# A change to a kernel

A Trainium2 kernel in raw Bass. Each change is traced through the code before it is run; then its result is given, and at the end why.

## The inputs

From the reference program:

~~~python
D_MODEL = 2048
BATCH = 1
SEQ = 256
DEPTH = 1
CHUNK = 64
EPS = 1e-6
A_HEADS = 8
A_DK = 128
A_DV = 128
A_CONV = 4
A_QK = A_HEADS * A_DK
A_V = A_HEADS * A_DV
B_HEADS = 4
B_DK = 128
B_DV = 256
B_GATE_RANK = 16
B_GATE_NORM = 16.0
B_QK = B_HEADS * B_DK
B_V = B_HEADS * B_DV
N_GROUPS = 4
EXP_PER_GROUP = 8
N_EXPERTS = N_GROUPS * EXP_PER_GROUP
TOPK_IN_GROUP = 2
D_FF_EXPERT = 512
ROW_BLOCK = 128
IN_SPLITS = (A_QK, A_QK, A_V, A_V, A_HEADS, A_HEADS,
             B_QK, B_QK, B_V, B_V, B_GATE_RANK, D_MODEL, D_MODEL)
IN_COLS = 2 * A_QK + 2 * A_V + 2 * A_HEADS + 2 * B_QK + 2 * B_V + B_GATE_RANK + 2 * D_MODEL
kernel_name = "hybrid_gdn_gla_hiermoe_block"
_drawn_inputs = setup_inputs
def setup_inputs(seed: int = 0) -> dict:
    key = jax.random.key(seed)
    ks = jax.random.split(key, 24)
    L, D = DEPTH, D_MODEL
    nrm = jax.random.normal
    dt = jnp.exp(jax.random.uniform(ks[4], (L, A_HEADS)) * (jnp.log(0.1) - jnp.log(0.001)) + jnp.log(0.001))
    return {
        "x": nrm(ks[0], (BATCH, SEQ, D), jnp.float32),
        "norm_mix": 1.0 + 0.01 * nrm(ks[1], (L, D)),
        "w_in": nrm(ks[2], (L, D, IN_COLS)) * D ** -0.5,
        "conv_a": nrm(ks[3], (L, A_CONV, 2 * A_QK + A_V)) * A_CONV ** -0.5,
        "a_log": jnp.log(jax.random.uniform(ks[5], (L, A_HEADS), minval=1.0, maxval=16.0)),
        "dt_bias": dt + jnp.log(-jnp.expm1(-dt)),
        "a_norm": 1.0 + 0.01 * nrm(ks[6], (L, A_DV)),
        "w_gk2": nrm(ks[7], (L, B_GATE_RANK, B_QK)) * B_GATE_RANK ** -0.5,
        "b_gk": 0.1 * nrm(ks[8], (L, B_QK)),
        "b_norm": 1.0 + 0.01 * nrm(ks[9], (L, B_DV)),
        "w_oa": nrm(ks[10], (L, A_V, D)) * A_V ** -0.5,
        "w_ob": nrm(ks[11], (L, B_V, D)) * B_V ** -0.5,
        "w_out": nrm(ks[12], (L, D, D)) * D ** -0.5,
        "norm_ffn": 1.0 + 0.01 * nrm(ks[13], (L, D)),
        "w_rg": nrm(ks[14], (L, D, N_GROUPS)) * D ** -0.5,
        "b_rg": 0.01 * nrm(ks[15], (L, N_GROUPS)),
        "w_re": nrm(ks[16], (L, D, N_GROUPS, EXP_PER_GROUP)) * D ** -0.5,
        "b_re": 0.01 * nrm(ks[17], (L, N_GROUPS, EXP_PER_GROUP)),
        "w1": nrm(ks[18], (L, N_EXPERTS, D, D_FF_EXPERT)) * D ** -0.5,
        "w3": nrm(ks[19], (L, N_EXPERTS, D, D_FF_EXPERT)) * D ** -0.5,
        "w2": nrm(ks[20], (L, N_EXPERTS, D_FF_EXPERT, D)) * D_FF_EXPERT ** -0.5,
        "norm_final": 1.0 + 0.01 * nrm(ks[21], (D,)),
    }
def setup_inputs(seed=0):
    import zlib
    import numpy as np
    out = dict(_drawn_inputs(seed))
    spreads = {}
    factors = {'norm_mix': 3.005,
     'a_norm': 8.0,
     'b_norm': 4.419,
     'norm_ffn': 3.853,
     'b_rg': 64.0,
     'b_re': 39.336,
     'norm_final': 30.522}
    for name, (base, spread) in spreads.items():
        noise = np.random.default_rng([zlib.crc32(name.encode()), seed]).standard_normal(out[name].shape)
        drawn = base * np.exp(spread * noise) if base else spread * noise
        out[name] = __import__('jax').numpy.asarray(drawn.astype(out[name].dtype))
    for name, factor in factors.items():
        out[name] = (out[name] * factor).astype(out[name].dtype)
    return out
~~~

## The kernel

This version passes the check below. Parts that the changes do not touch are left out, as marked.

~~~python
from contextlib import ExitStack
import concourse.bass as bass
from concourse import mybir
F32 = mybir.dt.float32
F32R = mybir.dt.float32r
I32 = mybir.dt.int32
ALU = mybir.AluOpType
ACT = mybir.ActivationFunctionType
AX = mybir.AxisListType
P = 128
D = 2048
SEQ = 256
NM = SEQ // P
KT = D // P
CB = 512
# ... lines 16 to 18 left out
CT = 4
CHUNK = CT * CB
HALF = D // 2
BCH = KT // CT
EPS = 1e-6
A_HEADS, A_D, TAPS = 8, 128, 4
# ... lines 25 to 29 left out
QSCALE = float(A_D) ** -0.5
# ... lines 31 to 52 left out
BLOCKS = ([("gla", i, C_BQ + CB * i) for i in range(6)]
          + [("gdn0", i, c) for i, c in enumerate((C_AQ, C_AK, C_AV, C_AZ))]
          + [("gdn1", i, c + CB) for i, c in enumerate((C_AQ, C_AK, C_AV))]
# ... lines 56 to 62 left out
MS = 2 * CT * CB
# ... lines 64 to 66 left out
GLA_STEPS = (["small", "cw", "smallT", "blrT", "gc", "gkT", "bqT", "bkT", "lv_eye"]
             + [f"lv{b}" for b in LEVELS] + ["kd", "bS", "bo0", "bo1", "obT0", "obT1"])
GDN_STEPS = (["zqT", "zkT", "zvT", "gcb", "ssq", "ktok", "vtok", "khT", "A", "PT", "Y1"]
             + [f"{w}{b}" for b in LEVELS[1:] for w in ("Tt", "Y", "dU") if b > 2 or w != "Tt"]
             + ["u0", "wT", "S", "v1", "oi", "o", "oaT"])
STEPS = GLA_STEPS + [f"{s}.{g}" for g in range(NG) for s in GDN_STEPS]
# ... lines 73 to 79 stand in the diff
     {"gcb": 9, "ssq": 2, "vtok": 1, "khT": 1, "PT": 1, "dU2": 1, "dU4": 1, "dU8": 1, "dU16": 1, "dU32": 1,
      "dU64": 1, "Y1": 1, "o": 3}.items()},
    {f"{k}.1": v for k, v in
     {"gcb": 8, "ssq": 1, "vtok": 1, "khT": 1, "PT": 0, "dU2": 1, "dU4": 1, "dU8": 1, "dU16": 1, "dU32": 1,
# ... lines 84 to 97 left out
def build(nc, x, norm_mix, w_in, conv_a, a_log, dt_bias, a_norm, w_gk2, b_gk, b_norm, w_oa, w_ob, w_out,
# ... lines 99 to 109 left out
    with ExitStack() as ctx:
        semaphores = {}
        def sem(name):
            if name not in semaphores:
                semaphores[name] = ctx.enter_context(nc.semaphore(name))
            return semaphores[name]
# ... lines 116 to 121 left out
        def split_tensor(name, at, size):
# ... lines 123 to 125 left out
        hTh = split_tensor("hT_hi", H0, KT * SEQ).rearrange("p (k t) -> p k t", k=KT)
        H1 = H0 + KT * SEQ
        hTl = split_tensor("hT_lo", H1, KT * SEQ).rearrange("p (k t) -> p k t", k=KT)
# ... lines 129 to 132 left out
        obT = obT_f.rearrange("p (k t) -> p k t", k=A_HEADS)
# ... lines 134 to 138 left out
        w_hi, w_lo = [], []
# ... lines 140 to 160 left out
        cw, at = cut(at, 3 * A_HEADS * TAPS)
# ... lines 162 to 184 left out
        rqk, at = cut(at, 16)
        rms, at = cut(at, 16)
        rmf, at = cut(at, 16)
# ... lines 188 to 222 left out
        T_ = names
# ... lines 224 to 278 left out
        psum = ctx.enter_context(nc.psum_tensor("psum", [P, 8 * CB], F32))
        def bank(i, n=CB):
            return psum[:, i * CB:i * CB + n]
# ... lines 282 to 298 left out
        def full(step):
            i = STEPS.index(step)
            return f"pair{i % 2}_full", i // 2 + 1
        def wait(eng, what):
            eng.wait_ge(sem(what[0]), what[1])
# ... lines 304 to 315 left out
        CHUNKS = CH_MERGE + BCH * NC
        def chunks_before(i):
            return FIRST_BLOCKS * BCH + sum(len(FILL[s]) for s in STEPS[:i])
        class Splitter:
# ... lines 320 to 331 left out
            def before(self, step, most=CHUNKS):
                i = STEPS.index(step)
                end, last = chunks_before(i), chunks_before(i - 1) if i else 0
                self.seen = end
                self.follow(min(end - min(1, end - last), self.x + most))
                if most == CHUNKS:
                    self.evacuate_to(end)
# ... lines 339 to 341 left out
        def _(sp):
# ... lines 343 to 345 left out
            def load(x, src):
                if x >= RING_A:
                    sp.wait_ge(sem("chunk"), x - RING_A + 1)
# ... lines 349 to 388 left out
            wait(sp, ("chunk", CHUNKS))
# ... lines 390 to 393 left out
            for half in range(2):
                for e in range(2):
# ... lines 396 to 399 left out
                    sp.dma_start(ringM[e][:, half * D:(half + 1) * D], w2_v[e, :, half * D:(half + 1) * D])\
                        .then_inc(sem("slotM0" if half else "part_in"), 16)
# ... lines 402 to 425 left out
            for half in range(2):
                for piece, (t0, t1) in enumerate(((0, 2), (2, 4)) if half == 0 else ((0, 2), (2, 3), (3, 4))):
                    for e in range(2):
                        slot, name = last_slot(RING_M + 2 * half + e, piece)
                        sp.dma_start(slot[:, t0 * HALF:t1 * HALF].rearrange("p (t n) -> p t n", t=t1 - t0),
                                     w2_h[2 * (PAIRS - 1) + e, :, t0:t1, half * HALF:(half + 1) * HALF])\
                            .then_inc(sem(f"w2_tail{half + piece - 1}" if piece else name), 16)
# ... lines 433 to 441 left out
        def _(pool):
            links = [0]
            def link(ins):
                links[0] += 1
                ins.then_inc(sem("pool_link"), 1)
                pool.wait_ge(sem("pool_link"), links[0])
# ... lines 448 to 475 left out
            def small(dst, src, name):
# ... lines 477 to 479 left out
            small(w3d[:, :, 2 * A_HEADS:NSM], win_v[:, :, C_LR:C_LR + RANK], "small_in")
            small(convw, conv_a[0], "small_in")
            small(T_["wgk2"][0:RANK, :], w_gk2[0], "small_in")
            small(dtb, dt_bias[0].partition_broadcast(P), "small_in")
            small(alog, a_log[0].partition_broadcast(P), "small_in")
            small(bgk, b_gk[0].rearrange("(h p) -> p h", p=P), "small_in")
            small(anorm, a_norm[0].rearrange("(p a) -> p a", a=1), "small_in")
            small(bnorm, b_norm[0].rearrange("(h p) -> p h", p=P), "small_in")
            small(nffn, norm_ffn[0].rearrange("(p k) -> p k", k=KT), "small_in")
            small(brg, b_rg[0].partition_broadcast(P), "small_in")
            small(bre, b_re[0].rearrange("g e -> (g e)").partition_broadcast(P), "small_in")
# ... lines 491 to 494 left out
            wait(pool, full("bqT"))
            wait(pool, full("bkT"))
            nc.gpsimd.memset(Z1[:, 0:2048], 0.0).then_inc(sem("pool_setup"), 1)
            wait(pool, ("b_ms", 1))
            nc.gpsimd.tensor_tensor(rmf[:, 0:8], rms[:, 0:8], pw[:, 0:8], ALU.pow).then_inc(sem("b_rf"), 1)
            wait(pool, ("attn", len(LEVELS)))
            masks(upper=False)
            for g in range(NG):
# ... lines 503 to 517 left out
                nc.gpsimd.tensor_tensor(rqk, ssqk, pw, ALU.pow).then_inc(sem("rqk"), 1)
# ... lines 519 to 527 left out
                for i, b in list(enumerate(LEVELS))[1:]:
                    if i >= 2:
                        wait(pool, full(f"Y{LEVELS[i - 2]}.{g}"))
                        if i == 2:
                            wait(pool, ("T", g * 6 + 1))
                    dst = T_["gB"] if i % 2 == 0 else T_["L1"]
# ... lines 534 to 543 stand in the diff
            wait(pool, ("zs", 1))
            wr = wsm.rearrange("p (k c) -> p k c", k=KT)
            small(wr[:, :, 0:GROUPS], w_rg[0].rearrange("(k p) g -> p k g", k=KT), "wr_in")
            small(wr[:, :, GROUPS:GROUPS + NE], w_re[0].rearrange("(k p) g e -> p k (g e)", k=KT), "wr_in")
            small(nfft, norm_ffn[0].rearrange("(k p) -> p k", k=KT), "wr_in")
# ... lines 549 to 584 left out
            for k in range(2):
                cs = slice(k * CB, (k + 1) * CB)
                for m in range(NM):
                    pool.wait_ge(sem("xadd"), more_rounds * (8 * PAIRS) + (8 * PAIRS + 2 * k + m + 1))
                    nc.gpsimd.tensor_tensor(xn[:, m, cs], x1[:, m, cs], nfin[:, cs], ALU.mult)\
# ... lines 590 to 595 left out
        def _(act):
            def high(x):
                act.wait_ge(sem(f"raw{x % RING_A}"), 16 * (x // RING_A + 1))
                if x >= NSPLIT:
                    act.wait_ge(sem("chunk"), x - NSPLIT + 1)
                nc.scalar.activation(w_hi[x % NSPLIT], ringA[:, x % RING_A, :], ACT.Copy).then_inc(sem("w_hi"), 1)
            def evac(b):
                which, i, _ = BLOCKS[b]
                act.wait_ge(sem("chunk"), BCH * (b + 1))
                if b == 0:
                    wait(act, ("rstd", 1))
                if which == "gdn1" and i == 0:
                    wait(act, ("obT", 2))
# ... lines 609 to 611 left out
                for m in range(NM):
                    if which in ("gateA", "gateB"):
                        j = nc.scalar.activation(dst[:, m, :], bank(2 * (b % 2) + m), ACT.Tanh,
                                                 scale=rstdh[:, m:m + 1])
                    else:
                        j = nc.scalar.activation(dst[:, m, :], bank(2 * (b % 2) + m), ACT.Copy,
                                                 scale=rstd[:, m:m + 1])
                j.then_inc(sem("z"), 1)
            def result(step):
                sp_.before(step)
                wait(act, full(step))
            def high_tokens(i):
                act.wait_ge(sem("xTp"), i + 1)
                for k in range(2):
                    j = nc.scalar.activation(hTh[:, 2 * i + k, :], bank(i)[:, k * SEQ:(k + 1) * SEQ], ACT.Copy,
                                             scale=nmix[:, 2 * i + k:2 * i + k + 1])
                j.then_inc(sem("hTh"), 1)
# ... lines 629 to 633 left out
            nc.scalar.activation(w_hi[0][:, 0:2 * CB], ringA[:, 0, 0:2 * CB], ACT.Copy).then_inc(sem("first_half"), 1)
            high_tokens(1)
            act.wait_ge(sem("raw0"), 16)
            nc.scalar.activation(w_hi[0][:, 2 * CB:], ringA[:, 0, 2 * CB:], ACT.Copy).then_inc(sem("w_hi"), 1)
# ... lines 638 to 661 left out
            nc.scalar.activation(mh(beta), zs3[:, :, 0:A_HEADS], ACT.Tanh, scale=0.5).then_inc(sem("tbeta"), 1)
            result("blrT")
            nc.scalar.activation(T_["blrT"][0:RANK, :], pair("blrT")[0:RANK, 0:SEQ], ACT.Copy)\
                .then_inc(sem("blrT"), 1)
# ... lines 666 to 671 left out
            sp_.before("gc")
# ... lines 673 to 675 left out
            sp_.before("gkT")
# ... lines 677 to 681 left out
            result("bqT")
            nc.scalar.activation(T_["bqT"], pair("bqT"), ACT.Copy, scale=QSCALE).then_inc(sem("bqT"), 1)
            for i, b in enumerate(LEVELS):
                if i == 0:
                    sp_.before("lv_eye")
# ... lines 687 to 689 left out
                nc.scalar.activation(T_["bE"], T_["bE"], ACT.Exp, scale=1.0 / GATE_NORM).then_inc(sem("bE"), 1)
                if i:
                    sp_.before(f"lv{LEVELS[i - 1]}")
            sp_.before("lv64")
            wait(act, ("edges", 1))
            nc.scalar.activation(T_["bE"], T_["bE"], ACT.Exp, scale=1.0 / GATE_NORM).then_inc(sem("bE"), 1)
            result("kd")
            nc.scalar.activation(T_["kdtok"], pair("kd")[:, 0:512], ACT.Copy).then_inc(sem("kdtok"), 1)
            result("bS")
            nc.scalar.activation(T_["bS"], pair("bS"), ACT.Copy).then_inc(sem("bS"), 1)
            bg = Z1[:, 4 * 1024:6 * 1024]
            nc.scalar.activation(T_["bth"], bg, ACT.Tanh, scale=0.5).then_inc(sem("bth"), 1)
            for i in range(2):
                result(f"bo{i}")
# ... lines 704 to 707 left out
            nc.scalar.activation(T_["bqT"], T_["bo"][:, 0:1024], ACT.Square)
            nc.scalar.activation(T_["bkT"], T_["bo"][:, 1024:2048], ACT.Square).then_inc(sem("b_sq"), 1)
            for g in range(NG):
                s = f".{g}"
                zg = [T_[f"zT{i}"][:, 0:zpad].rearrange("p (h t) -> p h t", h=GH) for i in range(3)]
                Zb = Z0 if g == 0 else Z1
                c = [Zb[:, i * 1024:(i + 1) * 1024] for i in range(3)]
                cwv = cw.rearrange("p (w h k) -> p w h k", w=3, h=A_HEADS)
# ... lines 716 to 722 stand in the diff
                act.wait_ge(sem("zqT"), g + 1)
                act.wait_ge(sem("zvT"), g + 1)
                for i in range(3):
                    for h in range(GH):
                        j = nc.scalar.activation(c[i].rearrange("p (h t) -> p h t", h=GH)[:, h, :],
# ... lines 728 to 744 stand in the diff
                    if i == 0:
                        sp_.before(f"Y{b}" + s)
                    act.wait_ge(sem("Y_half"), g * 6 + i + 1)
                    nc.scalar.activation(T_["Y"][:, 0:512], pair(f"Y{b}" + s)[:, 0:512], ACT.Copy)\
                        .then_inc(sem("Y"), 1)
                    wait(act, full(f"Y{b}" + s))
                    nc.scalar.activation(T_["Y"][:, 512:1024], pair(f"Y{b}" + s)[:, 512:1024], ACT.Copy)\
                        .then_inc(sem("Y"), 1)
                    sp_.before(f"Y{b}" + s)
                    sp_.rest()
                result("u0" + s)
                nc.scalar.activation(T_["T"][:, 0:512], pair("u0" + s)[:, 0:512], ACT.Copy).then_inc(sem("u0"), 1)
                wait(act, full("wT" + s))
                nc.scalar.activation(T_["nwT"], pair("wT" + s)[:, 0:512], ACT.Copy, scale=-1.0)\
                    .then_inc(sem("wT"), 1)
                wait(act, full("S" + s))
                nc.scalar.activation(T_["aS"], pair("S" + s)[:, 0:512], ACT.Copy).then_inc(sem("a_S"), 1)
                wait(act, full("v1" + s))
                nc.scalar.activation(T_["T"][:, 512:1024], pair("v1" + s)[:, 0:512], ACT.Copy).then_inc(sem("v1"), 1)
                nc.scalar.activation(T_["L1"], Zb[:, 3 * 1024:4 * 1024], ACT.Tanh, scale=0.5).then_inc(sem("tz"), 1)
                sp_.before("o" + s)
                wait(act, ("a_o", g + 1))
                nc.scalar.activation(T_["zT1"][:, 0:1024], T_["Y"], ACT.Square).then_inc(sem("a_sq"), 1)
            sp_.before(STEPS[-1])
            sp_.follow(CH_MIX)
            wait(act, ("oaT", NG))
            for i, o in enumerate((oaT_f, obT_f)):
                nc.scalar.activation(o_hi[i], o, ACT.Copy).then_inc(sem("o_hi"), 1)
            def high_columns(j):
                c = MERGE[j][0]
                act.wait_ge(sem("mTp"), j + 1)
                nc.scalar.activation(hTh[:, CT * c:CT * (c + 1), :].rearrange("p k t -> p (k t)"),
                                     psum[:, 6 * CB:8 * CB], ACT.Copy, scale=0.5).then_inc(sem("mTh"), 1)
            for j, (c, a_at, b_at, end) in enumerate(MERGE):
                if c >= PRE:
                    sp_.follow(a_at)
                    act.wait_ge(sem("chunk"), a_at)
                    if j:
                        wait(act, ("merged", j))
                    for m in range(NM):
                        i = nc.scalar.activation(tb[:, m, :], bank(m), ACT.Tanh, scale=rstdh[:, m:m + 1])
# ... lines 786 to 791 left out
            for c in range(NC):
                sp_.follow(min(CH_MERGE + BCH * (c + 1) + 1, CHUNKS))
                for m in range(NM):
# ... lines 795 to 797 left out
                    nc.scalar.activation(sqs, x1[:, m, c * CB:(c + 1) * CB], ACT.Square,
# ... lines 799 to 810 left out
            def h2_piece(b):
                for m in range(NM):
                    nc.scalar.activation(h2[:, m, 4 * b:4 * b + 4, :],
                                         x1[:, m, :].rearrange("p (c k) -> p k c", k=KT)[:, 4 * b:4 * b + 4, :],
                                         ACT.Copy, scale=rstd2[:, m:m + 1]).then_inc(sem("h2"), 1)
# ... lines 816 to 830 left out
            def gate_and_transpose(n):
                act.wait_ge(sem("slotM_free"), n * PER_PAIR + RING_M + 4)
                nc.scalar.activation(hid, bank(0), ACT.Tanh, scale=0.5).then_inc(sem("hth"), 1)
# ... lines 834 to 880 left out
        def _(dve):
            links = [0]
            def link(ins):
                links[0] += 1
                ins.then_inc(sem("dve_link"), 1)
                dve.wait_ge(sem("dve_link"), links[0])
            tt = nc.vector.tensor_tensor
            ts = nc.vector.tensor_scalar
            stt = nc.vector.scalar_tensor_tensor
            def low(x):
                dve.wait_ge(sem("w_hi"), x + 1)
                tt(w_lo[x % RING_A], ringA[:, x % RING_A, :], w_hi[x % NSPLIT].bitcast(F32), ALU.subtract)\
                    .then_inc(sem("w_lo"), 1)
            def result(step):
                sp_.before(step)
                wait(dve, full(step))
            def low_tokens(i):
                dve.wait_ge(sem("hTh"), i + 1)
# ... lines 899 to 901 left out
                j.then_inc(sem("hTl"), 1)
            dve.wait_ge(sem("nmix_in"), 16)
            low_tokens(0)
            dve.wait_ge(sem("first_half"), 1)
            tt(w_lo[0][:, 0:2 * CB], ringA[:, 0, 0:2 * CB], w_hi[0][:, 0:2 * CB].bitcast(F32), ALU.subtract)\
                .then_inc(sem("first_half"), 1)
            low_tokens(1)
            dve.wait_ge(sem("w_hi"), 1)
            tt(w_lo[0][:, 2 * CB:], ringA[:, 0, 2 * CB:], w_hi[0][:, 2 * CB:].bitcast(F32), ALU.subtract)\
                .then_inc(sem("w_lo"), 1)
# ... lines 912 to 923 left out
            nc.vector.tensor_copy(cw, pair("cw")[:, 0:96]).then_inc(sem("cw"), 1)
# ... lines 925 to 927 left out
            stt(na, xa, -1.0, xa, ALU.mult, ALU.min).then_inc(sem("gate_cols"), 1)
# ... lines 929 to 937 left out
            link(nc.vector.tensor_copy(gcol, pair("gc")[:, 0:half16]))
            tt(gdif, pair("gc")[:, half16:2 * half16], gcol, ALU.subtract).then_inc(sem("gate_cols"), 1)
# ... lines 940 to 947 left out
            stt(T_["bE"], T_["bT"], -1.0, T_["bT"], ALU.mult, ALU.min).then_inc(sem("gkn"), 1)
# ... lines 949 to 956 left out
            nc.vector.tensor_copy(T_["bkT"], pair("bkT")).then_inc(sem("bkT"), 1)
# ... lines 958 to 963 left out
            dve.wait_ge(sem("bkT"), 1)
# ... lines 965 to 972 left out
            for i, b in enumerate(LEVELS):
# ... lines 974 to 984 left out
                if i:
                    result(f"lv{LEVELS[i - 1]}")
                tt(halves(km)[0], halves(T_["bkT"])[0], elo, ALU.mult)
# ... lines 988 to 999 left out
            tt(units(T_["kdT"], B_HEADS), T_["bkT"].rearrange("p (h n t) -> p h n t", h=B_HEADS, n=NM)[:, :, 0, :],
               eu[:, :, 0, :], ALU.mult)
            result("lv64")
# ... lines 1003 to 1005 left out
            sp_.before("bS")
            dve.wait_ge(sem("bth"), 1)
            bg = Z1[:, 4 * 1024:6 * 1024]
            link(stt(T_["bth"], T_["bth"], 1.0, bg, ALU.add, ALU.mult))
            sp_.before("bo1")
            dve.wait_ge(sem("b_sq"), 1)
            nc.vector.reduce_sum(rms[:, 0:4], T_["bqT"].rearrange("p (h e) -> p h e", h=B_HEADS), axis=AX.X)
            link(nc.vector.reduce_sum(rms[:, 4:8], T_["bkT"].rearrange("p (h e) -> p h e", h=B_HEADS), axis=AX.X))
            ts(rms[:, 0:8], rms[:, 0:8], 1.0 / B_DV, EPS, ALU.mult, ALU.add).then_inc(sem("b_ms"), 1)
            wait(dve, ("b_rf", 1))
            o3 = T_["bo"].rearrange("p (u e) -> p u e", u=8)
            link(tt(o3, o3, rmf[:, 0:8].unsqueeze(2).to_broadcast([P, 8, B_DV]), ALU.mult))
            for n in range(NM):
                i = tt(T_["bo"][:, n * 1024:(n + 1) * 1024].rearrange("p (a c) -> p a c", a=2),
                       T_["bo"][:, n * 1024:(n + 1) * 1024].rearrange("p (a c) -> p a c", a=2),
                       T_["bth"].rearrange("p (a n c) -> p a n c", a=2, n=NM)[:, :, n, :], ALU.mult)
# ... lines 1022 to 1031 stand in the diff
                    j = ts(dst, src, bnorm[:, hf:hf + 1], 0.5, ALU.mult, ALU.mult)
                j.then_inc(sem("obT"), 1)
            for g in range(NG):
                s = f".{g}"
                Zb = Z0 if g == 0 else Z1
                c = [Zb[:, i * 1024:(i + 1) * 1024] for i in range(3)]
                zg = [T_[f"zT{i}"][:, 0:zpad].rearrange("p (h t) -> p h t", h=GH) for i in range(3)]
                hs_g = slice(g * GH, (g + 1) * GH)
                def per_unit(t):
                    return mh(t)[:, :, hs_g].rearrange("p n h -> p h n").unsqueeze(3).to_broadcast([P, GH, NM, P])
                def u4(t):
                    return t.rearrange("p (h n t) -> p h n t", h=GH, n=NM)
                if g:
# ... lines 1045 to 1051 stand in the diff
                for what, op, dst in (("Dn", ALU.max, "Dm"), ("DTn", ALU.min, "DT")):
                    link(tt(u4(T_[dst]), u4(pair("gcb" + s)), per_unit(gcol), ALU.subtract))
                    i = ts(T_[dst], T_[dst], 0.0, None, op)
# ... lines 1055 to 1060 stand in the diff
                    for k in range(1, TAPS):
                        if k < 3:
                            sp_.before("ssq" + s, most=1)
                        for h in range(GH):
                            wk = cwv[:, w, g * GH + h, k:k + 1]
                            src = zg[w][:, h, k:k + SEQ]
# ... lines 1067 to 1076 stand in the diff
                result("ktok" + s)
                tt(units(T_["zT0"][:, 0:1024]), units(pair("ktok" + s)),
                   rqk[:, 8:16].unsqueeze(2).to_broadcast([P, GU, P]), ALU.mult).then_inc(sem("ktok"), 1)
                result("vtok" + s)
                tt(u4(T_["zT2"][:, 0:1024]), u4(pair("vtok" + s)), per_unit(bhalf), ALU.mult)\
                    .then_inc(sem("vtok"), 1)
                result("A" + s)
# ... lines 1084 to 1087 left out
                result("PT" + s)
# ... lines 1089 to 1091 left out
                result("Y1" + s)
                dve.wait_ge(sem("L_first"), g + 1)
                stt(units(T_["U"]), units(pair("Y1" + s)), -1.0, idb, ALU.mult, ALU.add).then_inc(sem("U"), 1)
                stt(units(T_["T"]), units(T_["gB"]), -1.0, idb, ALU.mult, ALU.add).then_inc(sem("T"), 1)
                for i, b in enumerate(LEVELS[1:]):
                    if i:
                        wait(dve, full(f"Tt{b}" + s))
                        dve.wait_ge(sem("T"), 6 * g + i)
                        nc.vector.tensor_copy(T_["T"], pair(f"Tt{b}" + s)).then_inc(sem("T"), 1)
                    wait(dve, full(f"dU{b}" + s))
                    dve.wait_ge(sem("U"), 7 * g + i + 1)
                    tt(T_["U"], T_["U"], pair(f"dU{b}" + s), ALU.subtract).then_inc(sem("U"), 1)
                    sp_.before(f"dU{b}" + s)
                wait(dve, full("oi" + s))
                tt(units(T_["inter"], GH), units(pair("oi" + s)[:, 0:512], GH),
                   mh(eg)[:, 1, hs_g].unsqueeze(2).to_broadcast([P, GH, P]), ALU.mult).then_inc(sem("inter"), 1)
                wait(dve, full("o" + s))
# ... lines 1109 to 1112 left out
                sp_.before("o" + s)
                dve.wait_ge(sem("tz"), g + 1)
                link(stt(T_["L1"], T_["L1"], 1.0, Zb[:, 3 * 1024:4 * 1024], ALU.add, ALU.mult))
                dve.wait_ge(sem("a_sq"), g + 1)
                nc.vector.reduce_sum(rms[:, 0:8], units(T_["zT1"][:, 0:1024]), axis=AX.X).then_inc(sem("a_ms"), 1)
                wait(dve, ("a_rf", g + 1))
                link(tt(units(T_["Y"]), units(T_["Y"]), rmf[:, 0:8].unsqueeze(2).to_broadcast([P, GU, P]), ALU.mult))
# ... lines 1120 to 1123 left out
                result("oaT" + s)
                ts(oaT[:, g * GH:(g + 1) * GH, :], pair("oaT" + s).rearrange("p (h t) -> p h t", h=GH), anorm, 0.5,
                   ALU.mult, ALU.mult).then_inc(sem("oaT"), 1)
            sp_.before(STEPS[-1])
            sp_.follow(CH_MIX)
            for i, o in enumerate((oaT_f, obT_f)):
# ... lines 1130 to 1137 left out
            for j, (c, a_at, b_at, end) in enumerate(MERGE):
                cs = slice(c * CB, (c + 1) * CB)
# ... lines 1140 to 1142 left out
                dve.wait_ge(sem("chunk"), b_at)
# ... lines 1144 to 1147 left out
                dve.wait_ge(sem("chunk"), end)
# ... lines 1149 to 1158 left out
                tt(gateA[:, :, cs], gateA[:, :, cs], tyb, ALU.add).then_inc(sem("merged"), 1)
# ... lines 1160 to 1164 left out
            for c in range(NC):
                cs = slice(c * CB, (c + 1) * CB)
                sp_.follow(CH_MERGE + BCH * (c + 1))
                for m in range(NM):
                    if c == NC - 1 and m == 0:
                        wait(dve, ("first_part", 1))
                    else:
                        dve.wait_ge(sem("chunk"), CH_MERGE + BCH * (c + 1))
                    if c == 0 and m == 0:
                        dve.wait_ge(sem("x_back"), 16 * NM)
                    tt(x1[:, m, cs], bank(2 * (c % 2) + m), x1[:, m, cs], ALU.add).then_inc(sem("x1"), 1)
# ... lines 1176 to 1255 left out
            def expert_pair(n, u, more):
                dve.wait_ge(sem("hth"), n + 1)
                stt(hid, hid, 1.0, bank(0), ALU.add, ALU.mult).then_inc(sem("hs"), 1)
# ... lines 1259 to 1299 left out
            for m in range(NM):
                wait(dve, ("pool_end", 2 * NM + m + 1))
                stt(x1[:, m, HALF:D], x1[:, m, HALF:D], rstd2[:, m:m + 1], nfin[:, HALF:D], ALU.mult, ALU.mult)\
                    .then_inc(sem("y_hi"), 1)
        @block.tensor
        def _(pe):
            mm, tr = nc.tensor.matmul, nc.tensor.transpose
            def done(step, ins):
                ins.then_inc(sem(full(step)[0]), 1)
# ... lines 1309 to 1312 left out
            def chunk(x, m_banks, lhs, k0, start, stop, rows0=False):
                pe.wait_ge(sem("w_lo"), x + 1)
                wh, wl = w_hi[x % NSPLIT], w_lo[x % RING_A]
                for m in range(NM):
                    for k in range(CT):
                        cs, ms = slice(k * CB, (k + 1) * CB), slice(m * P, (m + 1) * P)
                        mm(m_banks[m], lhs[0][:, k0 + k, ms], wh[:, cs], start=(start and k == 0), stop=False)
                        mm(m_banks[m], lhs[0][:, k0 + k, ms], wl[:, cs], start=False, stop=False)
                        i = mm(m_banks[m], lhs[1][:, k0 + k, ms], wh[:, cs], start=False,
                               stop=(stop and k == CT - 1))
                    if rows0 and m == 0:
                        i.then_inc(sem("first_part"), 1)
                i.then_inc(sem("chunk"), 1)
            def project(x):
                b, h = divmod(x, BCH)
                if h == 0 and b >= 2:
                    pe.wait_ge(sem("z"), b - 1)
                chunk(x, (bank(2 * (b % 2)), bank(2 * (b % 2) + 1)), (hTh, hTl), h * CT, h == 0, h == BCH - 1)
            def fill(step):
                for x in FILL[step]:
                    project(x)
            def keep_running(times):
                for _ in range(times):
                    tr(bank(0)[:, 0:P], ident, ident)
            pe.wait_ge(sem("ident"), 1)
            keep_running(18)
            for m in range(NM):
                pe.wait_ge(sem(f"x_in{m}"), 16)
                for i in range(8):
                    for k in range(2):
                        j = tr(bank(i)[:, (k * NM + m) * P:(k * NM + m + 1) * P], xs0[:, m, 2 * i + k::KT], ident)
# ... lines 1344 to 1364 stand in the diff
                o = pair("small")[0:NSM, 0:SEQ]
                mm(o, sh[:, k, :], hTh[:, k, :], start=(k == 0), stop=False)
                mm(o, sl_[:, k, :], hTh[:, k, :], start=False, stop=False)
                i = mm(o, sh[:, k, :], hTl[:, k, :], start=False, stop=(k == KT - 1))
            done("small", i)
            fill("small")
            pe.wait_ge(sem("small_in"), SMALL)
            for j in range(3 * A_HEADS):
                i = tr(pair("cw")[:, j * TAPS:(j + 1) * TAPS], convw[:, j * P:(j + 1) * P], ident[0:TAPS, 0:TAPS])
            done("cw", i)
            fill("cw")
            wait(pe, ("small_t", 1))
            for m in range(NM):
                i = tr(pair("smallT")[:, m * NSM:(m + 1) * NSM], T_["bo"][0:NSM, m * P:(m + 1) * P],
                       ident[0:NSM, 0:NSM])
            done("smallT", i)
            fill("smallT")
            open_pair("blrT")
            wait(pe, ("zs", 1))
            for m in range(NM):
                i = tr(pair("blrT")[0:RANK, m * P:(m + 1) * P], zs3[:, m, 2 * A_HEADS:NSM], ident)
            done("blrT", i)
            fill("blrT")
            open_pair("gc")
            pe.wait_ge(sem("pool_setup"), 1)
            wait(pe, ("gdec", 1))
            mm(pair("gc")[:, 0:half16], upT, gdec, start=True, stop=True)
            done("gc", mm(pair("gc")[:, half16:2 * half16], ones, gdec, start=True, stop=True))
            fill("gc")
            open_pair("gkT")
            pe.wait_ge(sem("small_in"), SMALL)
            wait(pe, ("blrT", 1))
            for h in range(B_HEADS):
                i = mm(pair("gkT")[:, h * SEQ:(h + 1) * SEQ], T_["wgk2"][0:RANK, h * P:(h + 1) * P],
                       T_["blrT"][0:RANK, :], start=True, stop=True)
            done("gkT", i)
            fill("gkT")
            for name, blk in (("bqT", 0), ("bkT", 1)):
# ... lines 1403 to 1410 left out
            open_pair("lv_eye")
            wait(pe, ("bqT", 1))
            wait(pe, ("bkT", 1))
            for u in range(GU):
                sl = slice(u * P, (u + 1) * P)
                i = mm(pair("lv_eye")[:, sl], T_["bkT"][:, sl], T_["bqT"][:, sl], start=True, stop=True)
            done("lv_eye", i)
            fill("lv_eye")
# ... lines 1419 to 1470 left out
            for g in range(NG):
# ... lines 1472 to 1494 left out
                pe.wait_ge(sem("sq"), 2 * g + 2)
# ... lines 1496 to 1503 left out
                pe.wait_ge(sem("silu"), 3 * g + 3)
# ... lines 1505 to 1579 left out
            for j, (c, *_) in enumerate(MERGE):
# ... lines 1581 to 1586 left out
                for w, got in enumerate(("gya", "gyb")):
# ... lines 1588 to 1591 left out
                    for h in range(A_HEADS // CT):
                        chunk(x, (bank(2 + 2 * w), bank(3 + 2 * w)), (oh[w], ol[w]), h * CT, h == 0,
                              h == A_HEADS // CT - 1)
# ... lines 1595 to 1599 left out
            def transpose_x1(c):
# ... lines 1601 to 1604 left out
                if c == NC - 1:
                    for m in range(NM):
                        pe.wait_ge(sem("x1"), 2 * c + m + 1)
                        for k in range(CT):
                            i = tr(bank(4 + m)[:, k * P:(k + 1) * P],
                                   x1[:, m, (CT * c + k) * P:(CT * c + k + 1) * P], ident)
# ... lines 1611 to 1613 left out
                for k in range(CT):
                    for m in range(NM):
                        i = tr(bank(4 + k // 2)[:, ((k % 2) * NM + m) * P:((k % 2) * NM + m + 1) * P],
                               x1[:, m, (CT * c + k) * P:(CT * c + k + 1) * P], ident)
                i.then_inc(sem("x1Tp"), 1)
            def route(c):
                wait(pe, ("wr", 1))
                wait(pe, ("x1T", c + 1))
                for m in range(NM):
                    if c == NC - 1:
                        wait(pe, ("x1T", c + m + 1))
                    for k in range(CT):
                        i = mm(bank(6 + m, R), x1c[c % 2][:, k, m * P:(m + 1) * P],
                               wr[:, CT * c + k, :], start=(c == 0 and k == 0), stop=(c == NC - 1 and k == CT - 1))
                i.then_inc(sem("logits"), 1)
            for c in range(NC):
# ... lines 1630 to 1635 left out
                for h, (k_block, *_) in enumerate(MERGE):
# ... lines 1637 to 1640 left out
                    chunk(x, (bank(2 * (c % 2)), bank(2 * (c % 2) + 1)), (hTh, hTl), k_block * CT, h == 0,
# ... lines 1642 to 1644 left out
                        transpose_x1(c - 1)
                    if c and h == 2:
                        route(c - 1)
# ... lines 1648 to 1654 stand in the diff
            mm(bank(1)[:, NE:2 * NE], ones, Mt[:, 0:NE], start=False, stop=True).then_inc(sem("ranks"), 1)
            mm(bank(4, NE), ones, Mt[:, 0:NE], start=True, stop=False)
            mm(bank(4, NE), ones, Mt[:, NE:2 * NE], start=False, stop=True).then_inc(sem("ranks"), 1)
# ... lines 1658 to 1682 left out
            def last_down(n, u, arrived):
                def combine(k):
                    pe.wait_ge(sem("ylo"), n * NC + (k + 1))
                    for m in range(NM):
# ... lines 1687 to 1689 left out
                        ms = slice(m * P, (m + 1) * P)
                        mm(bank(j % 4), comb[u][:, ms], y_hi[k], start=True, stop=False)
                        mm(bank(j % 4), comb[u][:, ms], y_lo[k], start=False, stop=True).then_inc(sem("cmb"), 1)
                for piece in range(4):
                    half, tp = divmod(piece, 2)
                    if tp:
                        wait(pe, (f"w2_tail{half}", 32))
                    else:
                        src = arrived(8 + 2 * half)
                    for t in range(2):
                        if piece == 3 and t:
                            wait(pe, ("w2_tail2", 32))
                        for k in range(2):
                            for e in range(2):
                                i = mm(bank(4 + 2 * half + k)[e * CAP:(e + 1) * CAP, :],
# ... lines 1705 to 1714 left out
            def expert_pair(n, it, u, more, first=False):
# ... lines 1716 to 1721 left out
                for w in range(2):
# ... lines 1723 to 1726 left out
                    for q in range(4):
# ... lines 1728 to 1735 left out
                        for k in range(CT * q, CT * q + CT):
# ... lines 1737 to 1772 left out
                for k in range(NC):
# ... lines 1774 to 1777 left out
                    for m in range(NM):
                        if k >= 2:
                            pe.wait_ge(sem("xadd"), n * 8 + (8 + 2 * (k - 2) + m + 1))
                        ms = slice(m * P, (m + 1) * P)
# ... lines 1782 to 1787 stand in the diff
            expert_pair(0, 0, 0, True, first=True)
            wait(pe, ("rounds_ready", 1))
            more_rounds = pe.value_load(rounds_i[0:1, 1:2], min_val=0, max_val=SEQ // CAP - 1)
# ... lines 1791 to 1814 left out
~~~

## The check

Each version is built for the chip and then run in the instruction-level simulator with its race detector on. The run must end, and the outputs must be finite and agree with the reference within bounds. A version can fail by a data race, a semaphore race, a deadlock, NaN or inf, wrong values, a read of memory that it has not written, or a refusal by the build. The simulator fills memory that was never written with NaN and refuses most reads of bytes that still belong to an earlier tile.

## Change 1, to the kernel above

~~~diff
--- before.py
+++ after.py
@@ -73,7 +73,7 @@
 FIRST_BLOCKS = 2
 SPAN_BLOCKS = [7, 4 + PRE, 1 + NC]
 SPANS = [
-    {"small": 1, "smallT": 0, "cw": 1, "blrT": 2, "gc": 1, "gkT": 4, "bkT": 2, "lv_eye": 2, "lv1": 2, "lv2": 1,
+    {"small": 1, "smallT": 1, "cw": 1, "blrT": 1, "gc": 1, "gkT": 4, "bkT": 2, "lv_eye": 2, "lv1": 2, "lv2": 1,
      "lv4": 2, "lv8": 1, "lv16": 2, "lv32": 1, "lv64": 2, "kd": 1, "bo1": 3},
 ] + [
     {f"{k}.0": v for k, v in
@@ -534,10 +534,10 @@
                     nc.gpsimd.tensor_tensor(units(dst), units(T_["Dm"]),
                                             mask[b].unsqueeze(1).to_broadcast([P, GU, P]), ALU.mult)\
                         .then_inc(sem("L"), 1)
+                link(nc.gpsimd.tensor_scalar(rqk[:, 0:8], rqk[:, 0:8], QSCALE, None, ALU.mult))
+                link(nc.gpsimd.tensor_tensor(rmf[:, 8:16], rqk[:, 0:8], rqk[:, 0:8], ALU.mult))
                 wait(pool, ("a_ms", g + 1))
-                link(nc.gpsimd.tensor_scalar(rqk[:, 0:8], rqk[:, 0:8], QSCALE, None, ALU.mult))
-                link(nc.gpsimd.tensor_tensor(rms[:, 0:8], rms[:, 0:8], rqk[:, 0:8], ALU.mult))
-                link(nc.gpsimd.tensor_tensor(rms[:, 0:8], rms[:, 0:8], rqk[:, 0:8], ALU.mult))
+                link(nc.gpsimd.tensor_tensor(rms[:, 0:8], rms[:, 0:8], rmf[:, 8:16], ALU.mult))
                 link(nc.gpsimd.tensor_scalar(rms[:, 0:8], rms[:, 0:8], 1.0 / A_D, EPS, ALU.mult, ALU.add))
                 link(nc.gpsimd.tensor_tensor(rmf[:, 0:8], rms[:, 0:8], pw[:, 0:8], ALU.pow))
                 nc.gpsimd.tensor_tensor(rmf[:, 0:8], rmf[:, 0:8], rqk[:, 0:8], ALU.mult).then_inc(sem("a_rf"), 1)
@@ -716,7 +716,9 @@
                 if g == 0:
                     wait(act, ("cw", 1))
                 for i, w in ((0, "zqT"), (2, "zvT")):
-                    result(w + s)
+                    if i:
+                        sp_.before(w + s)
+                    wait(act, full(w + s))
                     nc.scalar.activation(zg[i][:, :, TAPS - 1:], pair(w + s).rearrange("p (h t) -> p h t", h=GH),
                                          ACT.Copy).then_inc(sem(w), 1)
                 wait(act, ("zkT", g + 1))
@@ -728,17 +730,19 @@
                                                  zg[i][:, h, 0:SEQ], ACT.Copy,
                                                  scale=cwv[:, i, g * GH + h, 0:1])
                     j.then_inc(sem("tap0"), 1)
-                for i in range(3):
-                    sp_.before("ssq" + s, most=2 if i else 3)
-                    act.wait_ge(sem("conv"), 3 * g + i + 1)
-                    nc.scalar.activation(T_[f"zT{i}"][:, 0:1024], c[i], ACT.Tanh, scale=0.5).then_inc(sem("tconv"), 1)
                 wait(act, ("Dn", g + 1))
                 nc.scalar.activation(T_["Dm"], T_["Dm"], ACT.Exp, scale=-1.0).then_inc(sem("expD"), 1)
                 wait(act, ("DTn", g + 1))
                 nc.scalar.activation(T_["DT"], T_["DT"], ACT.Exp).then_inc(sem("expDT"), 1)
-                for i in range(2):
-                    act.wait_ge(sem("silu"), 3 * g + i + 1)
-                    nc.scalar.activation(T_[f"zT{i}"][:, 0:1024], c[i], ACT.Square).then_inc(sem("sq"), 1)
+                for i, most in enumerate((3, 2, 1)):
+                    sp_.before("ssq" + s, most=most)
+                    if i == 2:
+                        for j in range(2):
+                            act.wait_ge(sem("silu"), 3 * g + j + 1)
+                            nc.scalar.activation(T_[f"zT{j}"][:, 0:1024], c[j], ACT.Square).then_inc(sem("sq"), 1)
+                        sp_.before("ssq" + s, most=1)
+                    act.wait_ge(sem("conv"), 3 * g + i + 1)
+                    nc.scalar.activation(T_[f"zT{i}"][:, 0:1024], c[i], ACT.Tanh, scale=0.5).then_inc(sem("tconv"), 1)
                 result("khT" + s)
                 nc.scalar.activation(T_["zT1"][:, 0:1024], pair("khT" + s), ACT.Copy).then_inc(sem("khT"), 1)
                 for i, b in enumerate(LEVELS[1:]):
@@ -1022,10 +1026,7 @@
             i.then_inc(sem("b_out"), 1)
             dve.wait_ge(sem("small_in"), SMALL)
             for i in range(2):
-                if i:
-                    wait(dve, full(f"obT{i}"))
-                else:
-                    result(f"obT{i}")
+                wait(dve, full(f"obT{i}"))
                 for hf in range(2):
                     src = pair(f"obT{i}").rearrange("p (h f t) -> p h f t", h=2, f=2)[:, :, hf, :]
                     dst = obT[:, 4 * i:4 * i + 4, :].rearrange("p (h f) t -> p h f t", f=2)[:, :, hf, :]
@@ -1045,7 +1046,7 @@
                     result(f"oaT.{g - 1}")
                 for i in range(3):
                     nc.vector.memset(zg[i][:, :, 0:TAPS - 1], 0.0)
-                result("zkT" + s)
+                wait(dve, full("zkT" + s))
                 nc.vector.tensor_copy(zg[1][:, :, TAPS - 1:], pair("zkT" + s).rearrange("p (h t) -> p h t", h=GH))\
                     .then_inc(sem("zkT"), 1)
                 result("gcb" + s)
@@ -1055,6 +1056,9 @@
                     i.then_inc(sem(what), 1)
                 nc.vector.memset(rms[:, 15:16], 0.0).then_inc(sem("gcb"), 1)
                 cwv = cw.rearrange("p (w h k) -> p w h k", w=3, h=A_HEADS)
+                def silu(w):
+                    dve.wait_ge(sem("tconv"), 3 * g + w + 1)
+                    stt(c[w], T_[f"zT{w}"][:, 0:1024], 1.0, c[w], ALU.add, ALU.mult).then_inc(sem("silu"), 1)
                 for w in range(3):
                     dve.wait_ge(sem("tap0"), 3 * g + w + 1)
                     c4 = c[w].rearrange("p (h t) -> p h t", h=GH)
@@ -1067,10 +1071,10 @@
                             i = stt(c4[:, h, :], src, wk, c4[:, h, :], ALU.mult, ALU.add)
                         if k < TAPS - 1:
                             link(i)
+                        if w and k == 1:
+                            silu(w - 1)
                     i.then_inc(sem("conv"), 1)
-                for w in range(3):
-                    dve.wait_ge(sem("tconv"), 3 * g + w + 1)
-                    stt(c[w], T_[f"zT{w}"][:, 0:1024], 1.0, c[w], ALU.add, ALU.mult).then_inc(sem("silu"), 1)
+                silu(2)
                 result("ssq" + s)
                 ts(ssqk, pair("ssq" + s)[:, 0:16], 4 * EPS, None, ALU.add).then_inc(sem("ssqk"), 1)
                 wait(dve, ("rqk", g + 1))
@@ -1344,21 +1348,35 @@
                     if m == NM - 1:
                         j.then_inc(sem("xTp"), 1)
             for half in range(2):
+                ks = (2 * half, 2 * half + 1)
+                wait(pe, ("w_hi", 1) if half else ("first_half", 1))
                 for m in range(NM):
+                    ms = slice(m * P, (m + 1) * P)
                     if half == 0:
                         wait(pe, ("hTl", m + 1))
+                    for k in ks:
+                        cs = slice(k * CB, (k + 1) * CB)
+                        mm(bank(m), hTh[:, k, ms], w_hi[0][:, cs], start=(k == 0), stop=False)
+                        mm(bank(m), hTl[:, k, ms], w_hi[0][:, cs], start=False, stop=False)
                     if m == 0:
                         wait(pe, ("w_lo", 1) if half else ("first_half", 2))
-                    for k in (2 * half, 2 * half + 1):
-                        cs, ms = slice(k * CB, (k + 1) * CB), slice(m * P, (m + 1) * P)
-                        mm(bank(m), hTh[:, k, ms], w_hi[0][:, cs], start=(k == 0), stop=False)
-                        mm(bank(m), hTh[:, k, ms], w_lo[0][:, cs], start=False, stop=False)
-                        i = mm(bank(m), hTl[:, k, ms], w_hi[0][:, cs], start=False, stop=False)
+                    for k in ks:
+                        i = mm(bank(m), hTh[:, k, ms], w_lo[0][:, k * CB:(k + 1) * CB], start=False, stop=False)
             i.then_inc(sem("chunk"), 1)
             for x in range(1, FIRST_BLOCKS * BCH):
                 if x < BCH:
                     wait(pe, ("hTl", 2 * x + 2))
-                project(x)
+                if x > 1:
+                    project(x)
+                    continue
+                for wait_for, lhs, w in ((("w_hi", 2), hTh, w_hi[1]), (None, hTl, w_hi[1]), (("w_lo", 2), hTh, w_lo[1])):
+                    if wait_for:
+                        wait(pe, wait_for)
+                    for m in range(NM):
+                        for k in range(CT):
+                            i = mm(bank(m), lhs[:, CT + k, m * P:(m + 1) * P], w[:, k * CB:(k + 1) * CB], start=False,
+                                   stop=False)
+                i.then_inc(sem("chunk"), 1)
             wait(pe, ("small_split", 2))
             sh, sl_ = [t.rearrange("p (k c) -> p k c", k=KT) for t in small_w]
             for k in range(KT):
@@ -1648,7 +1666,7 @@
             assert x == CHUNKS
             transpose_x1(NC - 1)
             route(NC - 1)
-            keep_running(30)
+            keep_running(36)
             wait(pe, ("Mt", 1))
             mm(bank(1)[:, 0:NE], upT, Mt[:, 0:NE], start=True, stop=True)
             mm(bank(1)[:, NE:2 * NE], upT, Mt[:, NE:2 * NE], start=True, stop=False)
@@ -1782,6 +1800,7 @@
                         mm(bank(4 + 2 * (k % 2) + m), comb[u][:, ms], y_hi[k], start=True, stop=False)
                         mm(bank(4 + 2 * (k % 2) + m), comb[u][:, ms], y_lo[k], start=False, stop=True)\
                             .then_inc(sem("cmb"), 1)
+            keep_running(6)
             wait(pe, ("first_sel", 1))
             for b in range(2):
                 gather(0, b, first=True)
~~~

### Trace

1. Hunks in order.
 - SPANS: smallT 0 to 1, blrT 2 to 1 (fill chunks).
 - Pool: rqk scaling moves ahead of `a_ms`; its square goes to rmf[:, 8:16].
 - ACT: the zqT wait loses its `before`; exps move ahead of the tanhs; squares go between tanh 1 and tanh 2.
 - DVE: obT0 and zkT become bare waits; silu(w) goes inside the conv loop.
 - PE: chunks 0 and 1 are reordered in banks 0 and 1; `keep_running` 30 to 36 and a new 6, all on bank 0.

2. SPANS. Do the totals still fill whole blocks? Span 0 is 1+1+1+1+1+4 = 9; bkT, lv_eye, lv1 give 15; lv2 to lv64 give 1+2+1+2+1+2 = 24; kd and bo1 give 28 = 7 × 4. FIRST_BLOCKS adds 8, so the GLA part ends at chunk 36, nine blocks. Only chunk 10 moves, from blrT's fill to smallT's. It is the third chunk of block 2 (8 to 11), so the `z` wait at a block's head stays at chunk 8. ACT's `result("blrT")` runs the splitter before its wait. A `before` stops at `end - 1` when the previous step has a fill, and PE needs that last chunk before the step, so the passing code itself implies a split lead of at least one chunk.

3. Pool. RAW chain: rqk scaled, linked; rmf[:, 8:16] = rqk squared, linked; then `a_ms`; then rms times that square. `link` waits on the completion semaphore after each, which is what the Trainium skill's GPSIMD page asks for where another Q7 core could matter. Algebra: rms·rqk² in one product instead of two; rounding only. The final multiply by scaled rqk remains.
 Does anything read unscaled rqk[:, 0:8] between? The printed DVE read is `rqk[:, 8:16]` for ktok; lines 1084 to 1087 are left out. rmf is `cut(at, 16)`, so columns 8 to 15 exist, and printed users of rmf take 0:8. The new bytes are written before they are read. Nothing printed conflicts.

4. Conv order, g = 0, circular wait? DVE: taps of w=0, conv=1; w=1 k=1, silu(0) waits tconv 1; taps, conv=2; w=2 k=1, silu(1) waits tconv 2; taps, conv=3; silu(2) waits tconv 3. ACT: expD and expDT need Dn and DTn, which DVE raises before its taps; tanh 0 on conv 1, tanh 1 on conv 2, squares on silu 1 and 2, tanh 2 on conv 3. silu 2 comes in w=2 k=1, ahead of conv 3, and needs only tconv 2, which ACT raises before waiting for silu. No cycle. For g = 1 all values shift by 3.

5. Splitter advances inside that loop. From a common base e, DVE's `most=1` calls fall at k = 1 and 2: +2 by conv 1, +3 before silu(0), +4 by conv 2, +5 before silu(1), +6 by conv 3. `low` waits `w_hi`. ACT: +3 before conv 1, +5 before conv 2, +6 before the silu waits, +7 before conv 3. ACT leads DVE's need at each stop (3≥2, 5≥4, 6≥5, 7≥6). The old total was also 3+2+2 = 7, so `before("khT")` starts from the same point.

6. tanh i overwrites zT{i}, the conv source, only after conv i+1 in count, which DVE raises after its own wait for ACT's `tap0` reads. Square j overwrites zT{j} after silu j+1, so DVE has read the tanh. silu(w-1) reads c[w-1], whose last tap reached ACT through `conv` and came back as `tconv`, so that DVE read-after-write is covered by a semaphore; the k=1 tap of c[w] has its own `link`. The sq count still reaches 2g+2 and silu 3g+3 for PE's waits. These accesses are ordered.

7. Dropped `before` calls: can PE starve? DVE last calls `before("bo1")`, end = 33; FILL of bo0 is 0, so follow(33). PE then runs bo1 and its 3 fills, chunks 33, 34, 35, before obT0. DVE now waits `full("obT0")` with no `low` in between; formerly follow(35) ran first. So follow(33) must already cover index 35, a lead of three chunks past the count. `low` has no chunk wait of its own, while `high(x)` waits chunk x-NSPLIT+1. At count 33, index 35 needs NSPLIT of at least 3. NSPLIT and `follow` are left out (lines 56 to 62, 320 to 331). ACT for g = 1 has the same demand: `before("o.0")`, 3 fills, then `full("zqT.1")`. Both places need exactly three; the printed lines neither confirm nor deny it.

8. Evacuation. After `before("bo1")` ACT has evacuated 33 // 4 = 8 blocks, 0 to 7. Block 6 (q) and 7 (k) are ready; block 8 (v) is evacuated by `before("zvT")`, which follows the zqT copy. PE must not want z ≥ 9 before zqT; lines 1472 to 1494 are left out. For g = 1: span sum 9+2+1+1+1+6+1+3 = 24, end 60; at o.0 the count is 57, so 14 blocks are out and gdn1's v is block 12. DVE's zkT wait for g = 1 follows `result("oaT.0")`, which covers chunk 59.

9. PE chunk 0. half 0: first_half ≥ 1 covers w_hi columns 0 to 1023; hTl ≥ m+1 covers bank m's old reader; start is True only at k = 0 of w_hi·hTh, the first matmul on each bank, so `has_written` is cleared once, as the PSUM page wants. w_lo is read after first_half ≥ 2, DVE's increment, itself ordered after ACT's. half 1: w_hi ≥ 1, w_lo ≥ 1. All three products occur per k; the last carries `chunk`.
 Chunk 1: hTl ≥ 4 gives hTh and hTl for k 4 to 7; w_hi ≥ 2 and w_lo ≥ 2 match `low(1)` and the old `w_lo, x + 1`. start and stop False equal h = 1 of 4. w_hi[1] is x % NSPLIT for NSPLIT ≥ 2. One increment, so chunk = 2.

10. keep_running. Bank 0's last printed DVE reader is the x1 add of c = 2; c = 3 uses banks 2 and 3. transpose_x1 uses 4 and 5, route 6 and 7, ranks 1 and 4. The six new transposes follow on PE and touch none of the banks DVE reads for ranks; later PE writes to bank 0 are in queue order. No reader of bank 0 shows in this span.

11. Weighing. Data ordering, counts and algebra hold where printed. The riskiest place is step 7: the bare waits on obT0 and zqT depend on a split lead of three chunks, with step 8's z wait beside it; a shortfall would be a deadlock. The removals are consistent with one lead in all places. The riskiest new access, the squares over zT0 and zT1, is closed by `act.wait_ge(sem("silu"), 3 * g + j + 1)`. A pass is the forecast, with deadlock the chief alternative.

Verdict before the run: it passes the check (chance of passing: 72 in 100).

### Result

The version passed the check.

## Why change 1 passed

A near version failed with a data race:

~~~text
PsumBankConflict: PSUM bank conflict (core 0): PE WRITE(psum) and the earlier Activation READ(psum) both use PSUM bank 1, partitions 0-31, and nothing orders them: the earlier instruction is Activation instruction #6 and engine PE is only synchronized with Activation instructions through #4.
Prior Instruction I-972 : ACT Activation out=[dt.float32r@hT_hi_49_set+768:[[4096, 128], [1, 256]]] in=[dt.float32@psum_set+768:[[4096, 128], [1, 256]], 0, dt.float32@arena_set+51787:[[53200, 128], [1, 1]], 0] func=ActivationFunctionType.Copy  update:S[hTh]++1
[cut]
~~~

From that version to this one:

~~~diff
--- before.py
+++ after.py
@@ -1351,15 +1351,16 @@
                 ks = (2 * half, 2 * half + 1)
                 wait(pe, ("w_hi", 1) if half else ("first_half", 1))
-                for k in ks:
-                    wait(pe, ("hTl", half + 1))
-                    for m in range(NM):
-                        cs, ms = slice(k * CB, (k + 1) * CB), slice(m * P, (m + 1) * P)
+                for m in range(NM):
+                    ms = slice(m * P, (m + 1) * P)
+                    if half == 0:
+                        wait(pe, ("hTl", m + 1))
+                    for k in ks:
+                        cs = slice(k * CB, (k + 1) * CB)
                         mm(bank(m), hTh[:, k, ms], w_hi[0][:, cs], start=(k == 0), stop=False)
                         mm(bank(m), hTl[:, k, ms], w_hi[0][:, cs], start=False, stop=False)
-                wait(pe, ("w_lo", 1) if half else ("first_half", 2))
-                for k in ks:
-                    for m in range(NM):
-                        cs, ms = slice(k * CB, (k + 1) * CB), slice(m * P, (m + 1) * P)
-                        i = mm(bank(m), hTh[:, k, ms], w_lo[0][:, cs], start=False, stop=False)
+                    if m == 0:
+                        wait(pe, ("w_lo", 1) if half else ("first_half", 2))
+                    for k in ks:
+                        i = mm(bank(m), hTh[:, k, ms], w_lo[0][:, k * CB:(k + 1) * CB], start=False, stop=False)
             i.then_inc(sem("chunk"), 1)
             for x in range(1, FIRST_BLOCKS * BCH):
~~~

The place that could most easily break is chunk 0 on PE. Its matmuls overwrite banks 0 and 1, which ACT (`high_tokens`) has just read as transposed tokens (DVE's `low_tokens` presumably too, but its body is left out): `high_tokens(i)` reads `bank(i)` and raises `hTh`, then `low_tokens(i)` waits `hTh` at i + 1 and raises `hTl`. So `hTl` at 2 means that ACT's reads of bank 1 are over.

The passing version has `wait(pe, ("hTl", m + 1))` under `if half == 0`, inside the m loop, before the first matmul into `bank(m)`: 1 before bank 0, 2 before bank 1. The old kernel had that wait in the same place.

The near version put k outside and waited `("hTl", half + 1)`. At half 0 that is 1, yet its m loop then writes `bank(1)`. The message says so: PE's write to bank 1 against ACT's read `psum_set+768` with `update:S[hTh]++1`, column 256 of bank 1, the k = 1 copy of `high_tokens(1)`; PE is synchronized only through Activation #4, the read is #6.

The rule, from the PSUM page: two engines on one bank and quadrant at once collide, so software must order them. The message applies it to bank 1, partitions 0-31.

The trace in hindsight. The forecast was right. Step 9 decided it: "hTl ≥ m+1 covers bank m's old reader", though it did not spell out that `hTl` follows `hTh`. Step 11 ranked the squares as the riskiest access and left chunk 0 aside. The recounted sums hold: 28 = 7 × 4, 24, ends 33, 36, 57 and 60. Steps 7 and 8 rested on left-out lines (`NSPLIT`, `follow`, the z waits); the run settles that the bare waits on obT0 and zqT do not deadlock. Steps 2, 3 and 10 also leaned on unprinted readers or fills; the pass shows no conflict there in the simulator, and says nothing of a chip.

To carry over. When matmuls are regrouped over PSUM banks that other engines have just read, check that the wait before the first write to each bank counts that bank's own last reader, not the outer loop's index.
